# Recurrent, attention and product-key expert trunk ending in a final norm

A Trainium2 kernel in Tile, and a series of changes to it. Each change is traced through the code, then its result is given.

The hidden state is eight `[P, T]` tiles, and every weight tile that `fetch` takes is loaded by the Sync queue, split into high and low F32R parts, and multiplied by the three matmuls of `mm3`, which accumulate in PSUM. `tally` squares each chunk of the state, sums the squares in `self.tot`, and uses two matmuls against `self.mean` to get the per-token mean for a norm. In `peer`, `route` finds the top 16 experts of each head on the Vector engine; gates of the first `TS` tokens are scattered into `self.G` in DRAM, and those of the other tokens are built in PSUM by `hots` and `bank_of_gates`. Semaphores and slots come from the tile framework, and `issue_after` adds order edges between instructions of one engine.

## The inputs

The reference program's inputs, by name, type and shape:

~~~text
x: float32 [1, 256, 1024]
p: float32 [2, 1, 256, 256]
norm_mix: float32 [2, 1024]
a_w_in: float32 [1, 1024, 2048]
a_conv_w: float32 [1, 4, 1024]
a_conv_b: float32 [1, 1024]
a_w_r: float32 [1, 8, 128, 128]
a_w_i: float32 [1, 8, 128, 128]
a_b_r: float32 [1, 1024]
a_b_i: float32 [1, 1024]
a_lambda: float32 [1, 1024]
a_w_out: float32 [1, 1024, 1024]
kv_norm: float32 [1024]
w_kv: float32 [1024, 2048]
b_w_q: float32 [1, 1024, 1024]
b_w_o: float32 [1, 1024, 1024]
norm_ffn: float32 [2, 1024]
peer_w_q: float32 [2, 1024, 2048]
peer_sub_keys: float32 [2, 8, 2, 128, 128]
peer_u: float32 [2, 16384, 1024]
peer_v: float32 [2, 16384, 1024]
norm_ple: float32 [2, 1024]
ple_w_gate: float32 [2, 1024, 1024]
ple_w_proj: float32 [2, 256, 1024]
final_norm: float32 [1024]
~~~

## The kernel

This version passes the check below.

~~~python
from contextlib import ExitStack
import concourse.bass as bass
import concourse.tile as tile
from concourse import mybir
from concourse._compat import with_exitstack
from concourse.masks import make_identity
F32 = mybir.dt.float32
F32R = mybir.dt.float32r
BF16 = mybir.dt.bfloat16
I32 = mybir.dt.int32
U32 = mybir.dt.uint32
AF = mybir.ActivationFunctionType
ALU = mybir.AluOpType
AX = mybir.AxisListType
PSUM = bass.MemoryType.PSUM
DRAM = bass.MemoryType.DRAM
P = 128
D = 1024
C = D // P
T = 256
DEPTH = 2
NK = 128
K = 16
HEADS = 8
TS = 128
QT = 4
NQ = (T - TS) // QT
PIECES = 16
EPS = 1e-6
LOWEST = -3.0e38
MASKED = -1.0e30
VECS = ["norm_mix0", "norm_mix1", "conv_w0", "conv_w1", "conv_w2", "conv_w3", "conv_b",
        "b_r", "b_i", "lam", "kv_norm", "norm_ffn0", "norm_ffn1", "norm_ple0", "norm_ple1",
        "final_norm"]
class Columns:
    def __init__(self, tiles):
        self.tiles = tiles
    def __getitem__(self, key):
        n = D // len(self.tiles)
        k = key[1].start // n
        return self.tiles[k][:, key[1].start - k * n:key[1].stop - k * n]
class Trunk:
    def __init__(self, ctx, tc, a):
        self.ctx, self.tc, self.nc, self.a = ctx, tc, tc.nc, a
        nc = self.nc
        self.const = ctx.enter_context(tc.tile_pool(name="const", bufs=1))
        self.hid = ctx.enter_context(tc.tile_pool(name="hid", bufs=1))
        self.raws = ctx.enter_context(tc.tile_pool(name="raws", bufs=3))
        self.halves = ctx.enter_context(tc.tile_pool(name="halves", bufs=3))
        self.small = ctx.enter_context(tc.tile_pool(name="small", bufs=1))
        self.dram = ctx.enter_context(tc.tile_pool(name="dram", bufs=1, space=DRAM))
        self.ps_acc = ctx.enter_context(tc.tile_pool(name="ps_acc", bufs=1, space=PSUM))
        self.ps_lin = ctx.enter_context(tc.tile_pool(name="ps_lin", bufs=2, space=PSUM))
        self.ps_misc = ctx.enter_context(tc.tile_pool(name="ps_misc", bufs=2, space=PSUM))
        self.n = 0
        self.lows = []
        c = self.const
        self.vec = c.tile([P, len(VECS), C], F32, name="vec")
        self.h = self.row_of(self.hid, "h")
        nc.sync.dma_start(self.vec, a["vecs"])
        self.ready = {}
        self.asked, self.cleared = [0] * DEPTH, [0] * DEPTH
        self.head = ExitStack()
        pool = self.head.enter_context(tc.tile_pool(name="head", bufs=1, side="right", reuse_waits="tile"))
        raw = [pool.tile([P, D // 2], F32, name=f"raw{k}") for k in range(2)]
        half = [self.pair(pool, [P, D // 2], f"w{k}") for k in range(2)]
        for i in range(C):
            nc.sync.dma_start(self.h[i], a["xT"][:, i])
            if i in (1, 3):
                nc.sync.dma_start(raw[i // 2], a["w_in"][C, :, i // 2 * 512:(i // 2 + 1) * 512])
        for k in range(2):
            self.split(raw[k], *half[k])
        self.ready["w_in", C] = [Columns([half[0][x], half[1][x]]) for x in range(2)]
        self.ahead("w_in", C + 1)
        self.mean = c.tile([P, 1], F32, name="mean")
        nc.vector.memset(self.mean, 1.0 / D)
        self.eps = c.tile([P, 1], F32, name="eps")
        nc.vector.memset(self.eps, EPS)
        self.least = c.tile([P, 1], F32, name="least")
        nc.vector.memset(self.least, 1.3e-35)
        self.ident = c.tile([P, P], F32, name="ident")
        make_identity(nc, self.ident)
        self.iota = c.tile([P, K], BF16, name="iota")
        nc.gpsimd.iota(self.iota, pattern=[[1, K]], base=0, channel_multiplier=0,
                       allow_small_or_imprecise_dtypes=True)
        self.pos = c.tile([P, 2], F32, name="pos")
        nc.gpsimd.iota(self.pos, pattern=[[P, 2]], base=0, channel_multiplier=1,
                       allow_small_or_imprecise_dtypes=True)
        self.ints = c.tile([P, NK], F32, name="ints")
        nc.gpsimd.iota(self.ints, pattern=[[1, NK]], base=0, channel_multiplier=0,
                       allow_small_or_imprecise_dtypes=True)
        self.zero = c.tile([P, 128], F32, name="zero")
        nc.vector.memset(self.zero, 0.0)
        self.G = [self.dram.tile([NK * NK * TS, 1], F32, name=f"G{l}") for l in range(DEPTH)]
    def row_of(self, pool, name):
        return [pool.tile([P, T], F32, name=f"{name}{i}") for i in range(C)]
    def uid(self, s):
        self.n += 1
        return f"{s}_{self.n}"
    def v(self, name, c):
        return self.vec[:, VECS.index(name), c:c + 1]
    def split(self, raw, hi, lo):
        self.copied = self.nc.scalar.copy(out=hi, in_=raw)
        self.lows.append(self.nc.vector.tensor_tensor(out=lo, in0=raw, in1=hi.bitcast(F32), op=ALU.subtract))
        return hi, lo
    def pair(self, pool, shape, tag, bufs=None):
        return [pool.tile(shape, F32R, tag=tag + k, name=self.uid(tag + k), bufs=bufs) for k in "HL"]
    def temp(self):
        return self.small.tile([P, T], F32, tag="temp", name=self.uid("temp"), bufs=2)
    def load(self, dst, src):
        with self.tc.issue_after(self.fetched.ins):
            self.nc.sync.dma_start(dst, src)
    def ahead(self, name, i, pool=None):
        self.ready[name, i] = self.fetch(name, i, pool)
    def fetch(self, name, i, pool=None):
        if (name, i) in self.ready:
            return self.ready.pop((name, i))
        raw = self.raws.tile([P, D], F32, tag="raw", name=self.uid("raw"))
        self.fetched = self.nc.sync.dma_start(raw, self.a[name][i])
        return self.split(raw, *self.pair(pool or self.halves, [P, D], "w"))
    def mm3(self, out, sH, sL, mH, mL, start, stop):
        mm = self.nc.tensor.matmul
        mm(out, lhsT=sH, rhs=mH, start=start, stop=False, skip_group_check=True)
        mm(out, lhsT=sH, rhs=mL, start=False, stop=False, skip_group_check=True)
        mm(out, lhsT=sL, rhs=mH, start=False, stop=stop, skip_group_check=True)
    def lin(self, name, i, xs, ps=None):
        wH, wL = self.fetch(name, i)
        if ps is None:
            ps = self.ps_lin.tile([P, T], F32, tag="lin", name=self.uid("lin"))
        for c in range(C):
            s = slice(c * P, (c + 1) * P)
            self.mm3(ps, wH[:, s], wL[:, s], xs[c][0], xs[c][1], c == 0, c == C - 1)
        return ps
    def lins(self, name, tiles, xs, ps=None, abreast=None):
        ps = ps or (lambda k: self.ps_lin.tile([P, T], F32, tag="lin", name=self.uid("lin")))
        n = abreast or 2
        first = [(self.fetch(name, i), ps(k)) for k, i in enumerate(tiles[:n])]
        for cs in ([c] for c in range(C)) if abreast else (range(C - 1), (C - 1,)):
            for (wH, wL), out in first:
                for c in cs:
                    s = slice(c * P, (c + 1) * P)
                    self.mm3(out, wH[:, s], wL[:, s], xs[c][0], xs[c][1], c == 0, c == C - 1)
        for _, out in first:
            yield out
        for k, i in enumerate(tiles[n:]):
            yield self.lin(name, i, xs, ps(k + n))
    def gain(self, pool, c, g, tag):
        hi, lo = self.pair(pool, [P, T], f"{tag}{c}")
        self.nc.scalar.activation(hi, self.h[c], AF.Copy, scale=self.v(g, c))
        self.lows.append(self.nc.vector.scalar_tensor_tensor(
            out=lo, in0=self.h[c], scalar=self.v(g, c), in1=hi.bitcast(F32), op0=ALU.mult, op1=ALU.subtract))
        return hi, lo
    def tally(self, pool, c, adder, tables=None):
        nc = self.nc
        if c == 0:
            self.tot = pool.tile([P, T], F32, tag="tot", name=self.uid("tot"))
        sq = pool.tile([P, T], F32, tag="sq", name=self.uid("sq"), bufs=2) if c else self.tot
        if c == C - 1:
            with self.tc.issue_after(tables.ins):
                tables = nc.scalar.preload_act_table_set("sqrt_and_others")
            with self.tc.issue_after(tables.ins):
                nc.scalar.activation(sq, self.h[c], AF.Square)
            adder = nc.vector
        else:
            nc.scalar.activation(sq, self.h[c], AF.Square)
        if c:
            adder.tensor_tensor(out=self.tot, in0=self.tot, in1=sq, op=ALU.add)
        if c < C - 1:
            return
        ps = self.ps_misc.tile([P, 512], F32, tag="misc", name=self.uid("ss"))
        for t in range(2):
            nc.tensor.matmul(ps[:, T + t:T + t + 1], lhsT=self.tot[:, t * P:(t + 1) * P], rhs=self.mean,
                             start=True, stop=True)
        r = self.small.tile([P, 2], F32, tag="r", name=self.uid("r"))
        self.sqrt = nc.scalar.activation(r, ps[:, T:T + 2], AF.Sqrt, bias=self.eps)
        nc.vector.reciprocal(r, r)
        for t in range(2):
            nc.tensor.matmul(ps[:, t * P:(t + 1) * P], lhsT=r[:, t:t + 1].to_broadcast([P, P]), rhs=self.ident,
                             start=True, stop=True)
        self.rstd = ps[:, :T], r
    def rstd_sb(self, pool):
        ps, r = self.rstd
        row = pool.tile([P, T], F32, tag="row", name=self.uid("row"))
        self.nc.scalar.copy(out=row, in_=ps)
        return row, r
    def add_h(self, c, ps):
        self.nc.vector.tensor_tensor(out=self.h[c], in0=self.h[c], in1=ps, op=ALU.add)
    def clear_some(self, l):
        self.asked[l] += 1
        if self.asked[l] % 3 and self.cleared[l] < PIECES:
            self.clear(l, self.cleared[l])
            self.cleared[l] += 1
    def clear(self, l, k):
        g = self.G[l].rearrange("(p k r f) one -> k p r (f one)", k=PIECES, p=NK, f=128)
        self.load(g[k], self.zero.unsqueeze(1).to_broadcast([P, NK * TS // PIECES // 128, 128]))
    def rglru(self):
        nc, a, tc = self.nc, self.a, self.tc
        V = nc.vector
        with ExitStack() as ph:
            pool = ph.enter_context(tc.tile_pool(name="lru", bufs=1, reuse_waits="tile"))
            gates = [pool.tile([P, 2, 2, P], F32, name=f"gates{i}") for i in range(C // 2)]
            G = nc.gpsimd
            lam = self.vec[:, VECS.index("lam"), :]
            tiny = lambda s: pool.tile([P, C], F32, name=self.uid(s))
            e, d, s, s2, acc, m = (tiny(k) for k in ("e", "d", "s", "s2", "acc", "m"))
            V.scalar_tensor_tensor(out=e, in0=lam, scalar=-1.0, in1=lam, op0=ALU.mult, op1=ALU.max)
            V.tensor_scalar(out=m, in0=lam, scalar1=-1.0, scalar2=0.0, op0=ALU.mult, op1=ALU.max)
            last = nc.scalar.activation(e, e, AF.Exp, scale=-1.0)
            xs = []
            for c in range(C):
                xs.append(self.gain(pool, c, "norm_mix0", "x"))
                self.tally(pool, c, V, last)
            row, _ = self.rstd_sb(pool)
            G.tensor_scalar(out=d, in0=e, scalar1=2.0, scalar2=None, op0=ALU.add)
            V.reciprocal(d, d)
            G.tensor_tensor(out=s, in0=e, in1=d, op=ALU.mult)
            G.tensor_tensor(out=s2, in0=s, in1=s, op=ALU.mult)
            G.tensor_scalar(out=acc, in0=s2, scalar1=1.0 / 21, scalar2=1.0 / 19, op0=ALU.mult, op1=ALU.add)
            for k in range(17, 0, -2):
                G.tensor_tensor(out=acc, in0=acc, in1=s2, op=ALU.mult)
                G.tensor_scalar(out=acc, in0=acc, scalar1=1.0 / k, scalar2=None, op0=ALU.add)
            G.tensor_tensor(out=acc, in0=acc, in1=s, op=ALU.mult)
            sp8, nsp8 = tiny("sp8"), tiny("nsp8")
            G.tensor_scalar(out=m, in0=m, scalar1=8.0, scalar2=None, op0=ALU.mult)
            G.tensor_scalar(out=acc, in0=acc, scalar1=16.0, scalar2=None, op0=ALU.mult)
            G.tensor_tensor(out=sp8, in0=acc, in1=m, op=ALU.add)
            G.tensor_scalar(out=nsp8, in0=sp8, scalar1=-1.0, scalar2=None, op0=ALU.mult)
            xc, rg, ig, av = (self.row_of(pool, k) for k in ("xc", "rg", "ig", "av"))
            spare = lambda k: self.ps_acc.tile([P, T], F32, tag=f"acc{k % 4}", name=self.uid("x"))
            lins = self.lins("w_in", range(C, 2 * C), xs, spare)
            for c in range(C):
                ps = next(lins)
                if c % 2 == 0:
                    if c + 1 < C:
                        self.ahead("w_in", C + c + 1)
                    self.load(gates[c // 2], a["w_gates"][c // 2])
                self.clear_some(0)
                o = xc[c]
                xb = pool.tile([P, T], F32, tag="xb", name=self.uid("xb"), bufs=2)
                V.tensor_tensor(out=xb, in0=ps, in1=row, op=ALU.mult)
                nc.scalar.activation(o, xb, AF.Identity, scale=self.v("conv_w3", c), bias=self.v("conv_b", c))
                for j in range(1, 4):
                    V.scalar_tensor_tensor(out=o[:, j:], in0=xb[:, :T - j], scalar=self.v(f"conv_w{3 - j}", c),
                                           in1=o[:, j:], op0=ALU.mult, op1=ALU.add)
                g = self.ps_misc.tile([P, 2, T], F32, tag="misc", name=self.uid("gate"))
                nc.tensor.matmul(g[:, 0], lhsT=gates[c // 2][:, c % 2, 0], rhs=o, start=True, stop=True)
                nc.tensor.matmul(g[:, 1], lhsT=gates[c // 2][:, c % 2, 1], rhs=o, start=True, stop=True)
                nc.scalar.activation(rg[c], g[:, 0], AF.Sigmoid, bias=self.v("b_r", c))
                last = nc.scalar.activation(ig[c], g[:, 1], AF.Sigmoid, bias=self.v("b_i", c))
            y = []
            for c in range(C):
                ps = self.lin("w_in", c, xs, self.ps_acc.tile([P, T], F32, tag=f"acc{c % 4}", name=self.uid("y")))
                self.clear_some(0)
                y.append(pool.tile([P, T], F32, name=f"y{c}"))
                V.tensor_tensor(out=y[c], in0=ps, in1=row, op=ALU.mult)
                r = rg[c]
                with tc.issue_after(last.ins):
                    nc.scalar.activation(av[c], r, AF.Exp, scale=nsp8[:, c:c + 1])
                    tanh = nc.scalar.activation(r, r, AF.Tanh, scale=sp8[:, c:c + 1])
                sq = pool.tile([P, T], F32, tag="asq", name=self.uid("asq"), bufs=2)
                G.tensor_tensor(out=sq, in0=av[c], in1=av[c], op=ALU.mult)
                V.scalar_tensor_tensor(out=r, in0=sq, scalar=1.0, in1=r, op0=ALU.add, op1=ALU.mult)
                G.tensor_tensor(out=ig[c], in0=ig[c], in1=xc[c], op=ALU.mult)
            for i in range(3):
                self.ahead("w_out", i, None if i else pool)
            for c in range(C):
                with tc.issue_after(tanh.ins):
                    sqrt = nc.scalar.activation(rg[c], rg[c], AF.Sqrt, bias=self.least)
            gs = []
            for c in range(-4, C):
                if c >= 0:
                    with tc.issue_after(sqrt.ins):
                        nc.scalar.activation(y[c], y[c], AF.Gelu_apprx_tanh)
                    V.tensor_tensor(out=y[c], in0=xc[c], in1=y[c], op=ALU.mult)
                    gs.append(self.split(y[c], *self.pair(pool, [P, T], f"g{c}")))
                k = c + 4
                if k < C:
                    (G if k >= 4 else V).tensor_tensor(out=ig[k], in0=ig[k], in1=rg[k], op=ALU.mult)
                    V.tensor_tensor_scan(out=xc[k], data0=av[k], data1=ig[k], initial=0.0,
                                         op0=ALU.mult, op1=ALU.add)
            split = self.copied
            self.head.close()
            self.before_peer()
            for c, ps in enumerate(self.lins("w_out", range(C), gs, spare, 3)):
                self.add_h(c, ps)
                self.x0.append(self.gain(self.first, c, "norm_ffn0", "x"))
                self.tally(self.first, c, G, split)
                self.clear_some(0)
            for i in range(2):
                self.ahead("w_q0", i)
    def attention(self):
        nc, a, V, tc = self.nc, self.a, self.nc.vector, self.tc
        with ExitStack() as ph:
            pool = ph.enter_context(tc.tile_pool(name="att", bufs=1, reuse_waits="tile"))
            work = ph.enter_context(tc.tile_pool(name="attw", bufs=2, reuse_waits="tile"))
            ntri = pool.tile([P, P], F32, name="ntri")
            nones = pool.tile([P, P], F32, name="nones")
            valid = pool.tile([P, P], F32, name="valid")
            hide = pool.tile([P, P], BF16, name="hide")
            identb = pool.tile([P, P], BF16, name="identb")
            make_identity(nc, identb)
            V.memset(nones, -1.0)
            nc.gpsimd.affine_select(out=ntri, in_=nones, pattern=[[-1, P]], compare_op=ALU.is_ge, fill=0.0,
                                    base=0, channel_multiplier=1)
            V.memset(valid, 1.0)
            nc.gpsimd.affine_select(out=valid, in_=valid, pattern=[[1, P]], compare_op=ALU.is_gt, fill=0.0,
                                    base=0, channel_multiplier=-1)
            V.tensor_scalar(out=hide, in0=valid, scalar1=-MASKED, scalar2=MASKED, op0=ALU.mult, op1=ALU.add)
            kT = self.row_of(pool, "kT")
            vv = pool.tile([P, 2, D], F32, name="vv")
            os = [self.pair(pool, [P, T], f"o{g}") for g in range(C)]
            xk = self.xk
            row, r = self.rstd_sb(pool)
            with tc.issue_after(self.sqrt.ins):
                tables = nc.scalar.preload_act_table_set("natural_log_exp_and_others")
            xq = []
            spare = lambda k: self.ps_acc.tile([P, T], F32, tag=f"acc{k % 4}", name=self.uid("k"))
            for c, ps in enumerate(self.lins("w_k", range(C), xk, spare)):
                self.clear_some(1)
                V.tensor_tensor(out=kT[c], in0=ps, in1=row, op=ALU.mult)
                xq.append(self.gain(pool, c, "norm_mix1", "xq"))
            acc = [self.ps_acc.tile([P, 512], F32, tag=f"acc{i}", name=self.uid("acc")) for i in range(4)]
            for c in range(C):
                wH, wL = self.fetch("w_v", c)
                self.clear_some(1)
                for i in range(4):
                    ts, ns = slice((i // 2) * P, (i // 2 + 1) * P), slice((i % 2) * 512, (i % 2 + 1) * 512)
                    self.mm3(acc[i], xk[c][0][:, ts], xk[c][1][:, ts], wH[:, ns], wL[:, ns], c == 0, c == C - 1)
            for i in range(2):
                self.ahead("w_qa", i)
            for i in range(4):
                nc.scalar.activation(vv[:, i // 2, (i % 2) * 512:(i % 2 + 1) * 512], acc[i], AF.Copy,
                                     scale=r[:, i // 2:i // 2 + 1])
            for g in range(C):
                ps = self.lin("w_qa", g, xq)
                self.clear_some(1)
                qT = work.tile([P, T], F32, tag="qT", name=self.uid("qT"))
                V.scalar_tensor_tensor(out=qT, in0=ps, scalar=0.125, in1=row, op0=ALU.mult, op1=ALU.mult)
                oT = self.temp()
                for j in range(2):
                    hs = slice(j * 64, (j + 1) * 64)
                    z = self.ps_misc.tile([P, 384], F32, tag="misc", name=self.uid("z"))
                    mm = nc.tensor.matmul
                    mm(z[:, :T], lhsT=kT[g][hs, :P], rhs=qT[hs, :], start=True, stop=False, skip_group_check=True)
                    mm(z[:, T:], lhsT=kT[g][hs, P:], rhs=qT[hs, P:], start=False, stop=False, skip_group_check=True)
                    sp = work.tile([P, 384], F32, tag="sp", name=self.uid("sp"))
                    nc.scalar.activation(sp, z, AF.Abs)
                    with tc.issue_after(tables.ins):
                        nc.scalar.activation(sp, sp, AF.Exp, scale=-1.0)
                        nc.scalar.activation(sp, sp, AF.Ln, bias=1.0)
                    V.scalar_tensor_tensor(out=sp, in0=z, scalar=0.0, in1=sp, op0=ALU.max, op1=ALU.add)
                    for b in (0, T):
                        V.tensor_tensor(out=sp[:, b:b + P], in0=sp[:, b:b + P], in1=valid, op=ALU.mult)
                    mm(z[:, :P], lhsT=identb, rhs=hide, start=False, stop=False, skip_group_check=True)
                    mm(z[:, T:], lhsT=identb, rhs=hide, start=False, stop=False, skip_group_check=True)
                    mm(z, lhsT=ntri, rhs=sp, start=False, stop=False, skip_group_check=True)
                    mm(z[:, P:T], lhsT=nones, rhs=sp[:, T:], start=False, stop=True, skip_group_check=True)
                    A = work.tile([P, 384], F32, tag="A", name=self.uid("A"))
                    exp = nc.scalar.activation(A, z, AF.Exp)
                    o = self.ps_acc.tile([P, 512], F32, tag=f"acc{j}", name=self.uid("o"))
                    cs = slice(g * P + j * 64, g * P + (j + 1) * 64)
                    mm(o[hs, :T], lhsT=vv[:, 0, cs], rhs=A[:, :T], start=True, stop=False, skip_group_check=True)
                    mm(o[hs, P:T], lhsT=vv[:, 1, cs], rhs=A[:, T:], start=False, stop=True, skip_group_check=True)
                    V.tensor_copy(out=oT[hs, :], in_=o[hs, :T])
                self.split(oT, *os[g])
            split = self.copied
            self.before_peer()
            for c, ps in enumerate(self.lins("w_o", range(C), os)):
                self.add_h(c, ps)
                self.x0.append(self.gain(self.first, c, "norm_ffn1", "x"))
                self.tally(self.first, c, nc.gpsimd, split)
                self.clear_some(1)
            for i in range(2):
                self.ahead("w_q1", i)
        self.side.close()
    def route(self, l, hd, pool, xs, r):
        nc, a, V = self.nc, self.a, self.nc.vector
        tl = lambda shape, dt, s, bufs=None: pool.tile(shape, dt, tag=s, name=self.uid(s), bufs=bufs)
        keys = tl([P, 2, NK], F32, "keys")
        self.load(keys, a[f"keys{l}"][:, 2 * hd:2 * hd + 2])
        ps_s = self.ps_acc.tile([P, 2, 2, NK], F32, tag=f"acc{hd % 4}", name=self.uid("ps_s"))
        if hd == 0:
            pss = list(self.lins(f"w_q{l}", range(2), xs))
        else:
            spare = lambda p: self.ps_acc.tile([P, T], F32, tag=f"acc{2 + p}", name=self.uid("q")) if hd == 1 else None
            pss = [self.lin(f"w_q{l}", 2 * hd + p, xs, spare(p)) for p in range(2)]
        for p in range(2):
            qT = self.small.tile([P, T], F32, tag="qT", name=self.uid("qT"), bufs=2)
            nc.scalar.copy(out=qT, in_=pss[p])
            for t in range(2):
                nc.tensor.matmul(ps_s[:, t, p], lhsT=qT[:, t * P:(t + 1) * P], rhs=keys[:, p],
                                 start=True, stop=True)
        S = ps_s
        sv, si = tl([P, 2, 2, K], F32, "sv"), tl([P, 2, 2, K], U32, "si")
        for t in range(2):
            for p in range(2):
                yield
                s, s2 = S[:, t, p], tl([P, NK], F32, "s2")
                V.max(out=sv[:, t, p, :8], in_=s)
                V.match_replace(out=s2, in_to_replace=sv[:, t, p, :8], in_values=s, imm_value=LOWEST)
                V.max(out=sv[:, t, p, 8:], in_=s2)
                V.max_index(out=si[:, t, p, :8], in_max=sv[:, t, p, :8], in_values=s)
                V.max_index(out=si[:, t, p, 8:], in_max=sv[:, t, p, 8:], in_values=s2)
        yield
        sif = tl([P, 2, 2, K], BF16, "sif")
        V.tensor_copy(out=sif, in_=si)
        cand, cand2 = tl([P, 2, 80], F32, "cand"), tl([P, 80], F32, "cand2")
        V.tensor_tensor(out=cand[:, :, :16], in0=sv[:, :, 1, :], in1=sv[:, :, 0, 0:1].to_broadcast([P, 2, 16]),
                        op=ALU.add)
        V.tensor_tensor(out=cand[:, :, 16:72].rearrange("p t (a b) -> p t a b", b=8),
                        in0=sv[:, :, 0, 1:8].unsqueeze(3).to_broadcast([P, 2, 7, 8]),
                        in1=sv[:, :, 1, 0:8].unsqueeze(2).to_broadcast([P, 2, 7, 8]), op=ALU.add)
        V.tensor_tensor(out=cand[:, :, 72:80], in0=sv[:, :, 0, 8:16],
                        in1=sv[:, :, 1, 0:1].to_broadcast([P, 2, 8]), op=ALU.add)
        cv, ci = tl([P, 2, K], F32, "cv"), tl([P, 2 * K], U32, "ci")
        for t in range(2):
            s = cand[:, t]
            V.max(out=cv[:, t, :8], in_=s)
            V.match_replace(out=cand2, in_to_replace=cv[:, t, :8], in_values=s, imm_value=LOWEST)
            V.max(out=cv[:, t, 8:], in_=cand2)
            V.max_index(out=ci[:, t * K:t * K + 8], in_max=cv[:, t, :8], in_values=s)
            V.max_index(out=ci[:, t * K + 8:(t + 1) * K], in_max=cv[:, t, 8:], in_values=cand2)
            if t == 0:
                yield
        yield
        gt, gs = tl([P, 2, K], F32, "gt"), tl([P, 2, 1], F32, "gs")
        V.tensor_tensor(out=gt, in0=cv, in1=cv[:, :, 0:1].to_broadcast([P, 2, K]), op=ALU.subtract)
        if r is not None:
            V.tensor_tensor(out=gt, in0=gt, in1=r.unsqueeze(2).to_broadcast([P, 2, K]), op=ALU.mult)
        nc.scalar.activation(gt, gt, AF.Exp)
        row, col = tl([P, 2 * K], U32, "row"), tl([P, 2 * K], U32, "col")
        V.tensor_scalar(out=row, in0=ci, scalar1=3, scalar2=None, op0=ALU.logical_shift_right)
        V.tensor_scalar(out=col, in0=ci, scalar1=7, scalar2=None, op0=ALU.bitwise_and)
        ab, tail, b8 = tl([P, 2 * K, 2], BF16, "ab"), tl([P, 2 * K], F32, "tail"), tl([P, 2 * K], F32, "b8")
        V.scalar_tensor_tensor(out=tail, in0=row, scalar=9.0, in1=col, op0=ALU.is_equal, op1=ALU.mult)
        V.tensor_scalar(out=b8, in0=row, scalar1=1.0, scalar2=8.0, op0=ALU.is_equal, op1=ALU.mult)
        V.tensor_scalar(out=ab[:, :, 0], in0=row, scalar1=-1.0, scalar2=0.0, op0=ALU.add, op1=ALU.max)
        V.tensor_tensor(out=ab[:, :, 0], in0=ab[:, :, 0], in1=tail, op=ALU.add)
        V.tensor_tensor(out=ab[:, :, 1], in0=col, in1=tail, op=ALU.subtract)
        V.tensor_tensor(out=ab[:, :, 1], in0=ab[:, :, 1], in1=b8, op=ALU.add)
        yield
        hot = tl([P, 4 * K, K], BF16, "hot")
        V.tensor_tensor(out=hot, in0=self.iota.unsqueeze(1).to_broadcast([P, 4 * K, K]),
                        in1=ab.rearrange("p k x -> p (k x)").unsqueeze(2).to_broadcast([P, 4 * K, K]),
                        op=ALU.is_equal)
        yield
        h4 = hot.rearrange("p (t k x) a -> p t k (x a)", t=2, x=2)
        V.tensor_tensor(out=h4, in0=h4,
                        in1=sif.rearrange("p t x a -> p t (x a)").unsqueeze(2).to_broadcast([P, 2, K, 2 * K]),
                        op=ALU.mult)
        yield
        ks = slice(hd * K, (hd + 1) * K)
        V.tensor_reduce(out=self.picks[:, :, ks].rearrange("p t k x -> p t (k x)"),
                        in_=hot.rearrange("p (t m) a -> p t m a", t=2), axis=AX.X, op=ALU.add)
        first, second = self.picks[:, 0, ks, 0], self.picks[:, 0, ks, 1]
        ef, ei = tl([P, K], F32, "ef"), self.places[:, ks]
        V.scalar_tensor_tensor(out=ef, in0=second, scalar=float(NK), in1=first, op0=ALU.mult, op1=ALU.add)
        V.tensor_scalar(out=ei, in0=ef, scalar1=float(TS), scalar2=self.pos[:, 0:1], op0=ALU.mult, op1=ALU.add)
        V.tensor_reduce(out=gs, in_=gt, axis=AX.X, op=ALU.add)
        V.reciprocal(gs, gs)
        V.tensor_tensor(out=self.shares[:, :, ks], in0=gt, in1=gs.to_broadcast([P, 2, K]), op=ALU.mult)
        assert self.cleared[l] == PIECES
        mates = []
        for k in range(hd * K, (hd + 1) * K):
            i = nc.gpsimd.indirect_dma_start(
                out=self.G[l][:, :], out_offset=bass.IndirectOffsetOnAxis(ap=self.places[:, k:k + 1], axis=0),
                in_=self.shares[:, 0, k:k + 1], in_offset=None, compute_op=ALU.add)
            for q in mates:
                self.tc.declare_no_dep(i.ins, q.ins, reason="a head's experts are distinct")
            mates.append(i)
        yield
    def turn_picks(self, pool):
        nc, V = self.nc, self.nc.vector
        ps = self.ps_acc.tile([P, 3, T - TS], F32, tag="acc3", name=self.uid("turn"))
        for i, src in enumerate((self.picks[:, 1, :, 0], self.picks[:, 1, :, 1], self.shares[:, 1])):
            nc.tensor.matmul(ps[:, i], lhsT=src, rhs=self.ident, start=True, stop=True)
        which = pool.tile([P, 2, T - TS], F32, name=self.uid("which"))
        gate = pool.tile([P, 2, T - TS], F32R, name=self.uid("gate"))
        nc.scalar.copy(out=which, in_=ps[:, :2])
        nc.scalar.copy(out=gate[:, 0], in_=ps[:, 2])
        V.tensor_tensor(out=gate[:, 1], in0=ps[:, 2], in1=gate[:, 0].bitcast(F32), op=ALU.subtract)
        self.which, self.gate = which, gate.bitcast(F32)
    def hots(self, pool, q):
        V = self.nc.vector
        ts = slice(q * QT, (q + 1) * QT)
        second = pool.tile([P, QT, NK], F32R, tag="second", name=self.uid("second"), bufs=2)
        V.tensor_tensor(out=second, in0=self.ints.unsqueeze(1).to_broadcast([P, QT, NK]),
                        in1=self.which[:, 1, ts].unsqueeze(2).to_broadcast([P, QT, NK]), op=ALU.is_equal)
        first = pool.tile([P, QT, 2, NK], F32R, tag="first", name=self.uid("first"), bufs=2)
        for j in range(QT):
            t = q * QT + j
            for x in range(2):
                V.tensor_scalar(out=first[:, j, x], in0=self.ints, scalar1=self.which[:, 0, t:t + 1],
                                scalar2=self.gate[:, x, t:t + 1], op0=ALU.is_equal, op1=ALU.mult)
        return second, first
    def bank_of_gates(self, q, hots, A, e):
        nc, V = self.nc, self.nc.vector
        second, first = hots
        ps = self.ps_acc.tile([P, QT, NK], F32, tag=f"acc{q % 4}", name=self.uid("gates"))
        for j in range(QT):
            for x in range(2):
                nc.tensor.matmul(ps[:, j], lhsT=second[:, j], rhs=first[:, j, x], start=j == 0 and x == 0,
                                 stop=x == 1, skip_group_check=True)
        ps = ps.rearrange("p j e -> p e j")
        ts = slice(TS + q * QT, TS + (q + 1) * QT)
        V.tensor_tensor(out=A[:, :e, ts], in0=A[:, :e, ts], in1=ps[:, :e], op=ALU.mult)
        nc.scalar.copy(out=A[:, e:, ts], in_=ps[:, e:])
    def before_peer(self):
        self.early_pool, self.first_pool = ExitStack(), ExitStack()
        self.early, self.first = (st.enter_context(self.tc.tile_pool(name=n, bufs=1, side="right", reuse_waits="tile"))
                                  for st, n in ((self.early_pool, "early"), (self.first_pool, "first")))
        self.x0 = []
    def peer(self, l):
        nc, a, V, tc = self.nc, self.a, self.nc.vector, self.tc
        NB, TAIL, NX = 4, 2, 2
        self.side = side = ExitStack()
        with ExitStack() as ph:
            ph.enter_context(self.early_pool)
            early = self.early
            with ExitStack() as up:
                pool = up.enter_context(tc.tile_pool(name="up", bufs=1, reuse_waits="tile"))
                self.picks = pool.tile([P, 2, HEADS * K, 2], F32, name=self.uid("picks"))
                self.shares = pool.tile([P, 2, HEADS * K], F32, name=self.uid("shares"))
                self.places = pool.tile([P, HEADS * K], I32, name=self.uid("places"))
                stage = up.enter_context(ExitStack())
                rt = stage.enter_context(tc.tile_pool(name="route", bufs=1, reuse_waits="tile"))
                with self.first_pool:
                    row, r = self.rstd
                    heads = [self.route(l, hd, rt, self.x0, r) for hd in range(NX)]
                    next(heads[0])
                    xs = []
                    for c in range(C):
                        x = self.temp()
                        V.scalar_tensor_tensor(out=x, in0=self.h[c], scalar=self.v(f"norm_ffn{l}", c),
                                               in1=row, op0=ALU.mult, op1=ALU.mult)
                        xs.append(self.split(x, *self.pair(pool, [P, T], f"x{c}")))
                    for hd in heads[1:]:
                        next(hd)
                acts = ph.enter_context(tc.tile_pool(name="acts", bufs=1, side="right", reuse_waits="tile"))
                A = acts.tile([P, NK, T], F32, name=self.uid("act"))
                while self.cleared[l] < PIECES:
                    self.clear_some(l)
                heads += [self.route(l, hd, rt, xs, None) for hd in range(NX, HEADS)]
                pieces = (hd for hd in heads for _ in hd)
                made, done, begun = [], 0, None
                for e in range(NK):
                    if begun is None and e >= 4:
                        for _ in range(2):
                            with tc.issue_after(self.lows[-1].ins):
                                if next(pieces, None) is None:
                                    begun = begun or e
                        if begun:
                            stage.close()
                            rt = stage.enter_context(tc.tile_pool(name="hots", bufs=1, reuse_waits="tile"))
                            with tc.issue_after(self.lows[-1].ins):
                                self.turn_picks(rt)
                    bank = self.ps_misc.tile([P, T], F32, tag="misc", name=self.uid("u")) if e % 4 > 1 else None
                    ps = self.lin(f"u{l}", e, xs, bank)
                    if begun:
                        with tc.issue_after(self.lows[-1].ins):
                            for hots in made:
                                self.bank_of_gates(NQ - 1 - done, hots, A, e)
                                done += 1
                            until = min(NQ, NQ * (e - begun + 1) // (NK - 3 - begun))
                            made = [self.hots(rt, NQ - 1 - q) for q in range(done, until)]
                    split = T - QT * done
                    if done:
                        g = rt.tile([P, T - TS], F32, tag="gelu", name=self.uid("gelu"), bufs=2)[:, :QT * done]
                        nc.scalar.activation(g, ps[:, split:], AF.Gelu_apprx_tanh)
                    gelu = nc.scalar.activation(A[:, e, :split], ps[:, :split], AF.Gelu_apprx_tanh)
                    if done:
                        V.tensor_tensor(out=A[:, e, split:], in0=g, in1=A[:, e, split:], op=ALU.mult)
                assert done == NQ
            acc = [self.ps_acc.tile([P, 2, T], F32, tag=f"acc{i}", name=self.uid("acc")) for i in range(4)]
            proj_pool = side.enter_context(tc.tile_pool(name="proj", bufs=1, reuse_waits="tile"))
            late = ph.enter_context(tc.tile_pool(name="late", bufs=3, reuse_waits="tile"))
            def gates(e):
                pool = late if e else early
                gt = pool.tile([P, NB, TS], F32, tag="gt", name=self.uid("gt"))
                self.load(gt, self.G[l].rearrange("(p e t) one -> p e (t one)", p=NK, t=TS)[:, e:e + NB])
                return gt
            ahead, tail = gates(0), []
            for e in range(NK):
                if e % NB == 0:
                    gt, ahead = ahead, gates(e + NB) if e + NB < NK else None
                gp = early if e < 2 else late
                with tc.issue_after(self.lows[-3].ins):
                    V.tensor_tensor(out=A[:, e, :TS], in0=A[:, e, :TS], in1=gt[:, e % NB], op=ALU.mult)
                wH, wL = self.split(A[:, e], *self.pair(gp, [P, T], "a", 2 if e < 2 else None))
                tail.append((e, self.fetch(f"v{l}", e), (wH, wL)))
                if NK - TAIL <= e < NK - 1:
                    continue
                for b in range(4):
                    for k, (vH, vL), (wH, wL) in tail:
                        for c in (2 * b, 2 * b + 1):
                            s = slice(c * P, (c + 1) * P)
                            self.mm3(acc[b][:, c % 2], vH[:, s], vL[:, s], wH, wL,
                                     k == 0 and c % 2 == 0, k == NK - 1)
                tail = []
        self.nextx = side.enter_context(tc.tile_pool(name="nextx", bufs=1, reuse_waits="tile"))
        self.xk, self.ys = [], []
        with ExitStack() as ph:
            pool = ph.enter_context(tc.tile_pool(name="ple", bufs=1, reuse_waits="tile"))
            proj = self.proj(l, proj_pool)
            for i in range(2):
                self.ahead(f"w_gate{l}", i)
            xs = []
            for c in range(C):
                self.add_h(c, acc[c // 2][:, c % 2])
                xs.append(self.gain(pool, c, f"norm_ple{l}", "x"))
                self.tally(pool, c, nc.gpsimd, gelu)
            row, _ = self.rstd_sb(pool)
            spare = lambda k: self.ps_acc.tile([P, T], F32, tag=f"acc{k % 4}", name=self.uid("gate"))
            lins = self.lins(f"w_gate{l}", range(C), xs, spare)
            gated = []
            helper = lambda c: V if c >= (C - 3 if l == DEPTH - 1 else C - 1) else nc.gpsimd
            for c in range(C + 1):
                if c < C:
                    g = pool.tile([P, T], F32, tag="gate", name=self.uid("gate"), bufs=3)
                    V.tensor_tensor(out=g, in0=next(lins), in1=row, op=ALU.mult)
                    sig = nc.scalar.activation(g, g, AF.Sigmoid)
                    gated.append(g)
                if c:
                    self.add_h(c - 1, gated[c - 1])
                    self.after_ple(l, c - 1)
                if c < C:
                    helper(c).tensor_tensor(out=g, in0=g, in1=proj[c], op=ALU.mult)
                if c:
                    self.tally(pool, c - 1, helper(c - 1), sig)
            if l == 0:
                for i in range(2):
                    self.ahead("w_k", i)
    def after_ple(self, l, c):
        if l == 0:
            self.xk.append(self.gain(self.nextx, c, "kv_norm", "xk"))
        else:
            y = self.nextx.tile([P, T], F32, name=f"y{c}")
            self.nc.vector.tensor_scalar(out=y, in0=self.h[c], scalar1=self.v("final_norm", c), scalar2=None,
                                         op0=ALU.mult)
            self.ys.append(y)
    def proj(self, l, pool):
        nc = self.nc
        raw = self.raws.tile([P, D], F32, tag="raw", name=self.uid("praw"))[:, :2 * T]
        self.load(raw, self.a["pT"][l])
        pH, pL = (x.rearrange("p (k t) -> p k t", k=2) for x in self.split(raw, *self.pair(pool, [P, 2 * T], "p")))
        ws = [self.fetch(f"w_proj{l}", k) for k in range(2)]
        proj = self.row_of(pool, "proj")
        for c in range(C):
            ps = self.ps_lin.tile([P, T], F32, tag="lin", name=self.uid("proj"))
            s = slice(c * P, (c + 1) * P)
            for k in range(2):
                self.mm3(ps, ws[k][0][:, s], ws[k][1][:, s], pH[:, k], pL[:, k], k == 0, k == 1)
            nc.scalar.copy(out=proj[c], in_=ps)
        return proj
    def finish(self):
        r, _ = self.rstd
        with self.tc.tile_pool(name="fin", bufs=1, reuse_waits="tile") as pool:
            for c in range(0, C, 2):
                y = pool.tile([P, 2, T], F32, name=f"y{c}")
                for k in range(2):
                    self.nc.vector.tensor_tensor(out=y[:, k], in0=self.ys[c + k], in1=r, op=ALU.mult)
                self.nc.sync.dma_start(self.a["out"][:, c:c + 2], y)
        self.side.close()
    def run(self):
        self.rglru()
        self.peer(0)
        self.attention()
        self.peer(1)
        self.finish()
@with_exitstack
def trunk(ctx, tc, a):
    Trunk(ctx, tc, a).run()
def layout(inputs):
    import numpy as np
    f = {k: np.asarray(v) for k, v in inputs.items()}
    def chunks(v):
        return v.reshape(C, P).T
    def tiles(w):
        k, n = w.shape
        t = w.reshape(k // P, P, n // P, P).transpose(2, 1, 0, 3)
        return np.ascontiguousarray(t).reshape(n // P, P, k)
    vec = {"norm_mix0": f["norm_mix"][0], "norm_mix1": f["norm_mix"][1], "conv_b": f["a_conv_b"][0],
           "b_r": f["a_b_r"][0], "b_i": f["a_b_i"][0], "lam": f["a_lambda"][0], "kv_norm": f["kv_norm"],
           "norm_ffn0": f["norm_ffn"][0], "norm_ffn1": f["norm_ffn"][1],
           "norm_ple0": f["norm_ple"][0], "norm_ple1": f["norm_ple"][1], "final_norm": f["final_norm"]}
    for j in range(4):
        vec[f"conv_w{j}"] = f["a_conv_w"][0, j]
    d = {"vecs": np.stack([chunks(vec[n]) for n in VECS], axis=1),
         "xT": f["x"][0].T.reshape(C, P, T).transpose(1, 0, 2),
         "pT": f["p"][:, 0].transpose(0, 2, 1).reshape(DEPTH, 2, P, T).transpose(0, 2, 1, 3).reshape(DEPTH, P, 2 * T),
         "w_in": tiles(f["a_w_in"][0]),
         "w_out": tiles(f["a_w_out"][0]),
         "w_gates": np.stack([f["a_w_r"][0], f["a_w_i"][0]], axis=1).reshape(C // 2, 2, 2, P, P).transpose(0, 3, 1, 2, 4),
         "w_k": tiles(f["w_kv"][:, :D]),
         "w_v": f["w_kv"][:, D:].reshape(C, P, D),
         "w_qa": tiles(f["b_w_q"][0]),
         "w_o": tiles(f["b_w_o"][0])}
    for l in range(DEPTH):
        d[f"w_q{l}"] = tiles(f["peer_w_q"][l])
        d[f"keys{l}"] = f["peer_sub_keys"][l].reshape(2 * HEADS, NK, P).transpose(2, 0, 1)
        d[f"u{l}"] = f["peer_u"][l].reshape(NK, NK, C, P).transpose(0, 3, 2, 1).reshape(NK, P, D)
        d[f"v{l}"] = f["peer_v"][l].reshape(NK, P, D)
        d[f"w_gate{l}"] = tiles(f["ple_w_gate"][l])
        d[f"w_proj{l}"] = f["ple_w_proj"][l].reshape(2, P, D)
    return {k: np.ascontiguousarray(v) for k, v in d.items()}
def kernel(**inputs):
    import numpy as np
    import concourse.bacc as bacc
    from concourse.bass_utils import run_bass_kernel_spmd
    arrays = layout(inputs)
    nc = bacc.Bacc("TRN2", target_bir_lowering=False, num_devices=1, dynamic_dma_scratch_size=4096)
    a = {k: nc.dram_tensor(k, v.shape, mybir.dt.from_np(v.dtype), kind="ExternalInput").ap()
         for k, v in arrays.items()}
    a["out"] = nc.dram_tensor("out", (P, C, T), F32, kind="ExternalOutput").ap()
    with tile.TileContext(nc) as tc:
        trunk(tc, a)
    r = run_bass_kernel_spmd(nc, [arrays], core_ids=[0])
    o = r.results[0]["out"]
    return np.ascontiguousarray(o.transpose(1, 0, 2).reshape(D, T).T).reshape(1, T, D)
~~~

## The check

Each version is built for the chip and then run in the instruction-level simulator with its race detector on. The run must end, and the outputs must be finite and agree with the reference within bounds. A version can fail by a data race (a PSUM bank conflict among them), a semaphore race, a deadlock, NaN or inf, wrong values, a read of memory that it has not written, or a refusal by the build. The simulator fills memory that was never written with NaN and refuses most reads of bytes that still belong to an earlier tile. Tile gives a tile its slot at its first write; tiles of one tag take their slots in the order in which the code first writes them, while other ready work may be reordered; a deadlock over slots is found when the kernel is built.

## Change 1, to the kernel above

This one passes the check and is taken as given; a later change starts from it.

~~~diff
--- before.py
+++ after.py
@@ -122,14 +122,14 @@
         mm = self.nc.tensor.matmul
         mm(out, lhsT=sH, rhs=mH, start=start, stop=False, skip_group_check=True)
         mm(out, lhsT=sH, rhs=mL, start=False, stop=False, skip_group_check=True)
-        mm(out, lhsT=sL, rhs=mH, start=False, stop=stop, skip_group_check=True)
+        self.product = mm(out, lhsT=sL, rhs=mH, start=False, stop=stop, skip_group_check=True)
     def lin(self, name, i, xs, ps=None):
         wH, wL = self.fetch(name, i)
         if ps is None:
             ps = self.ps_lin.tile([P, T], F32, tag="lin", name=self.uid("lin"))
         for c in range(C):
             s = slice(c * P, (c + 1) * P)
-            self.mm3(ps, wH[:, s], wL[:, s], xs[c][0], xs[c][1], c == 0, c == C - 1)
+            self.mm3(ps[:, :xs[c][0].shape[-1]], wH[:, s], wL[:, s], xs[c][0], xs[c][1], c == 0, c == C - 1)
         return ps
     def lins(self, name, tiles, xs, ps=None, abreast=None):
         ps = ps or (lambda k: self.ps_lin.tile([P, T], F32, tag="lin", name=self.uid("lin")))
@@ -150,7 +150,7 @@
         self.lows.append(self.nc.vector.scalar_tensor_tensor(
             out=lo, in0=self.h[c], scalar=self.v(g, c), in1=hi.bitcast(F32), op0=ALU.mult, op1=ALU.subtract))
         return hi, lo
-    def tally(self, pool, c, adder, tables=None):
+    def tally(self, pool, c, adder, tables=None, last=False):
         nc = self.nc
         if c == 0:
             self.tot = pool.tile([P, T], F32, tag="tot", name=self.uid("tot"))
~~~

## Change 2, to the kernel above

~~~diff
--- before.py
+++ after.py
@@ -22,7 +22,10 @@
 NK = 128
 K = 16
 HEADS = 8
-TS = 128
+NG, NJ = 6, 8
+X = NG * NJ
+TS = P + X
+LATE = 3
 QT = 4
 NQ = (T - TS) // QT
 PIECES = 16
@@ -462,7 +465,7 @@
         assert self.cleared[l] == PIECES
         mates = []
         for k in range(hd * K, (hd + 1) * K):
-            i = nc.gpsimd.indirect_dma_start(
+            i = self.nc.gpsimd.indirect_dma_start(
                 out=self.G[l][:, :], out_offset=bass.IndirectOffsetOnAxis(ap=self.places[:, k:k + 1], axis=0),
                 in_=self.shares[:, 0, k:k + 1], in_offset=None, compute_op=ALU.add)
             for q in mates:
@@ -488,7 +491,7 @@
                         in1=self.which[:, 1, ts].unsqueeze(2).to_broadcast([P, QT, NK]), op=ALU.is_equal)
         first = pool.tile([P, QT, 2, NK], F32R, tag="first", name=self.uid("first"), bufs=2)
         for j in range(QT):
-            t = q * QT + j
+            t = X + q * QT + j
             for x in range(2):
                 V.tensor_scalar(out=first[:, j, x], in0=self.ints, scalar1=self.which[:, 0, t:t + 1],
                                 scalar2=self.gate[:, x, t:t + 1], op0=ALU.is_equal, op1=ALU.mult)
~~~

The change raises TS from 128 to P + X, adds constants, offsets t in hots by X, and spells nc as self.nc in one call. Two things are to be checked: whether ps, which and gate in turn_picks have the columns that the matmuls against self.ident write and hots reads, and whether tokens P to TS get their gates in self.G.

`TS = P + X` is 128 + 48 = 176, so `T - TS` is 80. In `turn_picks`, `ps` is `[P, 3, T - TS]`, and `nc.tensor.matmul(ps[:, i], lhsT=src, rhs=self.ident, start=True, stop=True)` streams `self.ident`, which is `[P, P]`. The moving operand has 128 columns and `ps[:, 0]` has 80, so the first of the three matmuls is malformed as soon as layer 0 traces it. `which` and `gate` have 80 columns too, while `t = X + q * QT + j` reaches 48 + 79 = 127; that second fault comes later, because `hots` is called only after `turn_picks` returns.

For `self.G`, `route` forms `ei` from `self.picks[:, 0, ks, 0]`, its partner and `self.pos[:, 0:1]`, and scatters `in_=self.shares[:, 0, k:k + 1]`. That is one entry per partition, tokens 0 to 127. `clear` zeroes the columns of all 176 tokens, so tokens 128 to 175 keep zero gates when `A[:, e, :TS]` is multiplied. This third fault shows only in values, and the build stops at the matmul before any value exists.

Verdict: the build refuses it.

Result: the version was refused by the build.

~~~text
AssertionError: matmul output free dimension mismatch: expected 128 (rhs free dimension), but got 80
  line 675, in trunk: Trunk(ctx, tc, a).run()
  line 669, in run: self.peer(0)
  line 559, in peer: self.turn_picks(rt)
  line 479, in turn_picks: nc.tensor.matmul(ps[:, i], lhsT=src, rhs=self.ident, start=True, stop=True)
~~~

## Change 3, on top of change 1

~~~diff
--- before.py
+++ after.py
@@ -129,7 +129,7 @@
             ps = self.ps_lin.tile([P, T], F32, tag="lin", name=self.uid("lin"))
         for c in range(C):
             s = slice(c * P, (c + 1) * P)
-            self.mm3(ps[:, :xs[c][0].shape[-1]], wH[:, s], wL[:, s], xs[c][0], xs[c][1], c == 0, c == C - 1)
+            self.mm3(ps, wH[:, s], wL[:, s], xs[c][0], xs[c][1], c == 0, c == C - 1)
         return ps
     def lins(self, name, tiles, xs, ps=None, abreast=None):
         ps = ps or (lambda k: self.ps_lin.tile([P, T], F32, tag="lin", name=self.uid("lin")))
@@ -159,18 +159,26 @@
             with self.tc.issue_after(tables.ins):
                 tables = nc.scalar.preload_act_table_set("sqrt_and_others")
             with self.tc.issue_after(tables.ins):
-                nc.scalar.activation(sq, self.h[c], AF.Square)
+                self.square = nc.scalar.activation(sq, self.h[c], AF.Square)
             adder = nc.vector
         else:
             nc.scalar.activation(sq, self.h[c], AF.Square)
-        if c:
+        if c and (c < C - 1 or not last):
             adder.tensor_tensor(out=self.tot, in0=self.tot, in1=sq, op=ALU.add)
         if c < C - 1:
             return
         ps = self.ps_misc.tile([P, 512], F32, tag="misc", name=self.uid("ss"))
-        for t in range(2):
-            nc.tensor.matmul(ps[:, T + t:T + t + 1], lhsT=self.tot[:, t * P:(t + 1) * P], rhs=self.mean,
-                             start=True, stop=True)
+        parts = [self.tot, sq] if last else [self.tot]
+        if last:
+            mm = self.idle(20, self.product)
+        for k, part in enumerate(parts):
+            for t in range(2):
+                i = nc.tensor.matmul(ps[:, T + t:T + t + 1], lhsT=part[:, t * P:(t + 1) * P], rhs=self.mean,
+                                     start=k == 0 and t == 0, stop=k == len(parts) - 1, skip_group_check=True)
+                if last and k + t == 0:
+                    self.after(i, mm)
+            if last and k == 0:
+                self.idle(8, i)
         r = self.small.tile([P, 2], F32, tag="r", name=self.uid("r"))
         self.sqrt = nc.scalar.activation(r, ps[:, T:T + 2], AF.Sqrt, bias=self.eps)
         nc.vector.reciprocal(r, r)
@@ -178,6 +186,17 @@
             nc.tensor.matmul(ps[:, t * P:(t + 1) * P], lhsT=r[:, t:t + 1].to_broadcast([P, P]), rhs=self.ident,
                              start=True, stop=True)
         self.rstd = ps[:, :T], r
+    def idle(self, n, after):
+        blank = self.small.tile([P, T], BF16, tag="blank", name=self.uid("blank"))
+        self.nc.gpsimd.memset(blank, 0.0)
+        out = self.ps_acc.tile([P, T], F32, tag="acc0", name=self.uid("idle"))
+        with self.tc.issue_after(after.ins):
+            for _ in range(n):
+                mm = self.nc.tensor.matmul(out, lhsT=blank[:, :P], rhs=blank, start=True, stop=True)
+        return mm
+    def after(self, i, q):
+        self.tc.add_manual_dep(i.ins, q.ins.name, mybir.DependencyInfo(
+            mybir.DependencyClass.NoSync, mybir.DependencyReason.DATA), reason="in order")
     def rstd_sb(self, pool):
         ps, r = self.rstd
         row = pool.tile([P, T], F32, tag="row", name=self.uid("row"))
@@ -613,7 +632,8 @@
             spare = lambda k: self.ps_acc.tile([P, T], F32, tag=f"acc{k % 4}", name=self.uid("gate"))
             lins = self.lins(f"w_gate{l}", range(C), xs, spare)
             gated = []
-            helper = lambda c: V if c >= (C - 3 if l == DEPTH - 1 else C - 1) else nc.gpsimd
+            helper = lambda c: V if c >= (C - 5 if l == DEPTH - 1 else C - 1) else nc.gpsimd
+            adder = lambda c: nc.gpsimd if l == DEPTH - 1 else helper(c)
             for c in range(C + 1):
                 if c < C:
                     g = pool.tile([P, T], F32, tag="gate", name=self.uid("gate"), bufs=3)
@@ -622,11 +642,15 @@
                     gated.append(g)
                 if c:
                     self.add_h(c - 1, gated[c - 1])
-                    self.after_ple(l, c - 1)
+                    if c < C or l < DEPTH - 1:
+                        self.after_ple(l, c - 1)
                 if c < C:
                     helper(c).tensor_tensor(out=g, in0=g, in1=proj[c], op=ALU.mult)
                 if c:
-                    self.tally(pool, c - 1, helper(c - 1), sig)
+                    self.tally(pool, c - 1, adder(c - 1), sig, l == DEPTH - 1)
+                    if c == C and l == DEPTH - 1:
+                        with tc.issue_after(self.square.ins):
+                            self.after_ple(l, c - 1)
             if l == 0:
                 for i in range(2):
                     self.ahead("w_k", i)
@@ -635,8 +659,7 @@
             self.xk.append(self.gain(self.nextx, c, "kv_norm", "xk"))
         else:
             y = self.nextx.tile([P, T], F32, name=f"y{c}")
-            self.nc.vector.tensor_scalar(out=y, in0=self.h[c], scalar1=self.v("final_norm", c), scalar2=None,
-                                         op0=ALU.mult)
+            self.nc.scalar.activation(y, self.h[c], AF.Copy, scale=self.v("final_norm", c))
             self.ys.append(y)
     def proj(self, l, pool):
         nc = self.nc
~~~

The change feeds the final norm's last square to the mean matmul separately, puts filler from idle before and between those matmuls, moves work between engines, and drops lin's slice. Two things are to be checked: whether the start flags make columns T and T + 1 of ps sum both parts exactly, and whether idle's blank and acc0 tiles get their slots without a cycle of waits.

With `last`, `self.tot` holds chunk 0 and receives chunks 1 to 6, and chunk 7 stays in `sq` alone. `ps` is `[P, 512]` F32, one 2 KiB bank, and of the four mean matmuls only k = 0, t = 0 has `start`. By the PSUM page of the Trainium skill that flag clears the written-bits of the whole bank. Tile keeps accesses to one bank of a tile in their traced order, so column T is then overwritten, t = 1 finds T + 1 clear and overwrites it, and both k = 1 matmuls find set bits and add. The fillers write `acc0`, another bank, so each square counts once.

`blank` and `acc0` have one slot each. The 20 fillers need `self.product`, a Pool memset and `acc0`, which is free once the Vector multiply has read its last gate product (k = 4). The second memset and `acc0` tile wait for those 20; the 8 fillers also follow k = 0, t = 1. Nothing earlier waits for the 8, so the waits run one way.

`AF.Copy` with `scale` forms the product that `tensor_scalar` formed, `self.ys` still fills from 0 to 7, and every `xs` tile is 256 wide, as `ps` is.

Verdict: it passes the check.

Result: the version passed the check.

## Change 4, on top of change 3

~~~diff
--- before.py
+++ after.py
@@ -163,7 +163,7 @@
             adder = nc.vector
         else:
             nc.scalar.activation(sq, self.h[c], AF.Square)
-        if c and (c < C - 1 or not last):
+        if c:
             adder.tensor_tensor(out=self.tot, in0=self.tot, in1=sq, op=ALU.add)
         if c < C - 1:
             return
~~~

The change drops a condition in tally, so that the add of sq into self.tot runs for every c above zero, whatever last is. Two things are to be checked: whether each chunk's square enters the sum in ps exactly once when parts holds self.tot and sq, and whether the first mean matmul can wait for that add and for idle's matmuls without a cycle.

At c = 7 of the final norm, `tally` sets `adder = nc.vector` and, with the bare `if c:`, runs `adder.tensor_tensor(out=self.tot, in0=self.tot, in1=sq, op=ALU.add)`. `self.tot` now holds the squares of chunks 0 to 7. Then `parts = [self.tot, sq] if last else [self.tot]` gives two parts, and the k = 1 matmuls add `sq` to columns T and T + 1, whose bits k = 0 has set. Chunks 0 to 6 enter once and chunk 7 enters twice.

The first mean matmul waits for the Vector add, which needs the Scalar square and the Pool add of chunk 6, and for the 20 fillers, which need `self.product`, one memset and `acc0`. Neither branch waits for the other or for the matmul, so there is no cycle.

The run therefore ends with the sum S + s7 in place of S. With eight chunks of equal energy the mean is 9/8 of its value, and `self.rstd` is sqrt(8/9), or 0.943, of its value. `finish` multiplies all eight chunks by that row, so the outputs are too small in magnitude.

Verdict: it gives wrong values.

Result: the version gave wrong values.

~~~text
output 0 (1, 256, 1024): relative error 5.638e-02 (under 2e-2 is asked for); farthest at (0, 123, 1022): -74.97528076171875 for -80.95132446289062
~~~

## Change 5, to the kernel above

~~~diff
--- before.py
+++ after.py
@@ -54,6 +54,10 @@
         self.ps_misc = ctx.enter_context(tc.tile_pool(name="ps_misc", bufs=2, space=PSUM))
         self.n = 0
         self.lows = []
+        self.product = self.filler = None
+        self.blank = self.const.tile([P, T], BF16, name="blank")
+        nc.gpsimd.memset(self.blank, 0.0)
+        self.idle(22)
         c = self.const
         self.vec = c.tile([P, len(VECS), C], F32, name="vec")
         self.h = self.row_of(self.hid, "h")
@@ -118,32 +122,52 @@
         raw = self.raws.tile([P, D], F32, tag="raw", name=self.uid("raw"))
         self.fetched = self.nc.sync.dma_start(raw, self.a[name][i])
         return self.split(raw, *self.pair(pool or self.halves, [P, D], "w"))
+    def idle(self, n, out=None, start=True):
+        if out is None:
+            out = self.ps_misc.tile([P, T], F32, tag="misc", name=self.uid("idle"))
+        for k in range(n):
+            i = self.nc.tensor.matmul(out, lhsT=self.blank[:, :P], rhs=self.blank, start=start and k == 0,
+                                      stop=True, skip_group_check=True)
+            if self.product is not None:
+                self.follow(i, self.product)
+            self.product = self.filler = i
+    def follow(self, i, q):
+        self.tc.add_manual_dep(i.ins, q.ins.name, mybir.DependencyInfo(
+            mybir.DependencyClass.NoSync, mybir.DependencyReason.DATA), reason="in order")
     def mm3(self, out, sH, sL, mH, mL, start, stop):
         mm = self.nc.tensor.matmul
-        mm(out, lhsT=sH, rhs=mH, start=start, stop=False, skip_group_check=True)
+        i = mm(out, lhsT=sH, rhs=mH, start=start, stop=False, skip_group_check=True)
+        if self.filler is not None:
+            self.follow(i, self.filler)
+            self.filler = None
         mm(out, lhsT=sH, rhs=mL, start=False, stop=False, skip_group_check=True)
-        mm(out, lhsT=sL, rhs=mH, start=False, stop=stop, skip_group_check=True)
+        self.product = mm(out, lhsT=sL, rhs=mH, start=False, stop=stop, skip_group_check=True)
     def lin(self, name, i, xs, ps=None):
         wH, wL = self.fetch(name, i)
         if ps is None:
-            ps = self.ps_lin.tile([P, T], F32, tag="lin", name=self.uid("lin"))
+            ps = self.ps_lin.tile([P, 2 * T], F32, tag="lin", name=self.uid("lin"))[:, :T]
         for c in range(C):
             s = slice(c * P, (c + 1) * P)
             self.mm3(ps, wH[:, s], wL[:, s], xs[c][0], xs[c][1], c == 0, c == C - 1)
         return ps
-    def lins(self, name, tiles, xs, ps=None, abreast=None):
-        ps = ps or (lambda k: self.ps_lin.tile([P, T], F32, tag="lin", name=self.uid("lin")))
-        n = abreast or 2
-        first = [(self.fetch(name, i), ps(k)) for k, i in enumerate(tiles[:n])]
-        for cs in ([c] for c in range(C)) if abreast else (range(C - 1), (C - 1,)):
-            for (wH, wL), out in first:
+    def lins(self, name, tiles, xs, ps=None, abreast=2, apart=C // 2, gaps=None):
+        ps = ps or (lambda k: self.ps_lin.tile([P, 2 * T], F32, tag="lin", name=self.uid("lin")))
+        first = [(self.fetch(name, i), ps(k)) for k, i in enumerate(tiles[:abreast])]
+        gaps = gaps or {}
+        for cs in [range(apart)] + [[c] for c in range(apart, C)]:
+            for k, ((wH, wL), out) in enumerate(first):
                 for c in cs:
+                    if (k, c) in gaps:
+                        self.idle(gaps[k, c], out[:, T:], c == 0)
                     s = slice(c * P, (c + 1) * P)
-                    self.mm3(out, wH[:, s], wL[:, s], xs[c][0], xs[c][1], c == 0, c == C - 1)
+                    self.mm3(out[:, :T], wH[:, s], wL[:, s], xs[c][0], xs[c][1], c == 0, c == C - 1)
         for _, out in first:
-            yield out
-        for k, i in enumerate(tiles[n:]):
-            yield self.lin(name, i, xs, ps(k + n))
+            yield out[:, :T]
+        for k, i in enumerate(tiles[abreast:], abreast):
+            out = ps(k)
+            if k in gaps:
+                self.idle(gaps[k], out[:, T:])
+            yield self.lin(name, i, xs, out[:, :T])
     def gain(self, pool, c, g, tag):
         hi, lo = self.pair(pool, [P, T], f"{tag}{c}")
         self.nc.scalar.activation(hi, self.h[c], AF.Copy, scale=self.v(g, c))
@@ -261,11 +285,13 @@
                 G.tensor_tensor(out=sq, in0=av[c], in1=av[c], op=ALU.mult)
                 V.scalar_tensor_tensor(out=r, in0=sq, scalar=1.0, in1=r, op0=ALU.add, op1=ALU.mult)
                 G.tensor_tensor(out=ig[c], in0=ig[c], in1=xc[c], op=ALU.mult)
-            for i in range(3):
-                self.ahead("w_out", i, None if i else pool)
             for c in range(C):
                 with tc.issue_after(tanh.ins):
                     sqrt = nc.scalar.activation(rg[c], rg[c], AF.Sqrt, bias=self.least)
+            with tc.issue_after(sqrt.ins):
+                for i in range(3):
+                    self.ahead("w_out", i, None if i else pool)
+            self.idle(56)
             gs = []
             for c in range(-4, C):
                 if c >= 0:
@@ -281,7 +307,7 @@
             split = self.copied
             self.head.close()
             self.before_peer()
-            for c, ps in enumerate(self.lins("w_out", range(C), gs, spare, 3)):
+            for c, ps in enumerate(self.lins("w_out", range(C), gs, spare, 3, 0, {(0, c): 2 for c in range(1, C)})):
                 self.add_h(c, ps)
                 self.x0.append(self.gain(self.first, c, "norm_ffn0", "x"))
                 self.tally(self.first, c, G, split)
@@ -314,8 +340,8 @@
             with tc.issue_after(self.sqrt.ins):
                 tables = nc.scalar.preload_act_table_set("natural_log_exp_and_others")
             xq = []
-            spare = lambda k: self.ps_acc.tile([P, T], F32, tag=f"acc{k % 4}", name=self.uid("k"))
-            for c, ps in enumerate(self.lins("w_k", range(C), xk, spare)):
+            spare = lambda k: self.ps_acc.tile([P, 2 * T], F32, tag=f"acc{k % 4}", name=self.uid("k"))
+            for c, ps in enumerate(self.lins("w_k", range(C), xk, spare, gaps={(0, c): 3 for c in (5, 6, 7)})):
                 self.clear_some(1)
                 V.tensor_tensor(out=kT[c], in0=ps, in1=row, op=ALU.mult)
                 xq.append(self.gain(pool, c, "norm_mix1", "xq"))
@@ -610,7 +636,7 @@
                 xs.append(self.gain(pool, c, f"norm_ple{l}", "x"))
                 self.tally(pool, c, nc.gpsimd, gelu)
             row, _ = self.rstd_sb(pool)
-            spare = lambda k: self.ps_acc.tile([P, T], F32, tag=f"acc{k % 4}", name=self.uid("gate"))
+            spare = lambda k: self.ps_acc.tile([P, 2 * T], F32, tag=f"acc{k % 4}", name=self.uid("gate"))
             lins = self.lins(f"w_gate{l}", range(C), xs, spare)
             gated = []
             helper = lambda c: V if c >= (C - 3 if l == DEPTH - 1 else C - 1) else nc.gpsimd
~~~

The change adds filler matmuls from idle, orders them with follow, widens several PSUM tiles to 2 * T, reworks lins, and issues the w_out fetches after sqrt. Two things are to be checked: whether every out given to lins with gaps, w_out's spare included, has columns beyond T, and whether fillers inside an open accumulation group leave the has_written bits of out[:, :T] set.

Two callers give `gaps` to `lins`. In `attention`, `spare` makes `[P, 2 * T]` tiles, so `out[:, T:]` has 256 columns there. In `rglru`, `spare` is still `self.ps_acc.tile([P, T], F32, tag=f"acc{k % 4}", name=self.uid("x"))`, and the `w_out` call passes it with `abreast` 3, `apart` 0 and keys (0, 1) to (0, 7). At c = 0 no key matches and three tiles get their products. At c = 1, k = 0, `self.idle(gaps[k, c], out[:, T:], c == 0)` slices columns 256 to 256 of a 256-column tile. That slice is empty but is not `None`, so `idle` keeps it as `out` and issues a matmul whose `rhs=self.blank` streams 256 columns into zero.

As for the bits, fillers at c of 1 or more get `start` False. By the Trainium skill's PSUM page a plain matmul without the start flag clears no bits, so a filler in columns 256 to 511 leaves those of `out[:, :T]` set. That place holds for `w_k`, but `rglru` is traced first and its first `w_out` filler is malformed, so the build stops there.

Verdict: the build refuses it.

Result: the version was refused by the build.

~~~text
AssertionError: matmul output free dimension mismatch: expected 256 (rhs free dimension), but got 0
  line 691, in run: self.rglru()
  line 310, in rglru: for c, ps in enumerate(self.lins("w_out", range(C), gs, spare, 3, 0, {(0, c): 2 for c in range(1, C)})):
  line 161, in lins: self.idle(gaps[k, c], out[:, T:], c == 0)
  line 129, in idle: i = self.nc.tensor.matmul(out, lhsT=self.blank[:, :P], rhs=self.blank, start=start and k == 0,
~~~
